# A change to a kernel

A Trainium2 kernel in Tile. Each change is traced through the code before it is run; then its result is given, and at the end why.

## The inputs

From the reference program:

~~~python
D_MODEL = 1024
BATCH = 1
SEQ = 1024
DEPTH = 2
DEC_BATCH = 8
DEC_SEQ = 1
PAST_LEN = 2048
PAGE_SIZE = 128
HEAD_DIM = 64
DILATED_GROUPS = ((128, 1), (512, 4), (2048, 16))
N_DIL = len(DILATED_GROUPS)
HEADS_PER_GROUP = 4
ATT_QKV = N_DIL * HEADS_PER_GROUP * HEAD_DIM
ATT_OUT = HEADS_PER_GROUP * HEAD_DIM
CONV_DIM = D_MODEL - ATT_OUT
CONV_WIDTH = 31
D_IN = 3 * ATT_QKV + 2 * CONV_DIM
D_FF = 4 * D_MODEL
ROT_DIM = HEAD_DIM // 4
ROPE_THETA = 500000.0
BLK = 128
ATT_SCALE = HEAD_DIM ** -0.5
RMS_EPS = 1e-6
LN_EPS = 1e-5
NEG_INF = -1e30
kernel_name = "hybrid_dilated_attn_conformer_decoder_step"
_drawn_inputs = setup_inputs
def setup_inputs(seed: int = 0) -> dict:
    key = jax.random.key(seed)
    ks = jax.random.split(key, 20)
    f32 = jnp.float32
    def nrm(k, shape, scale):
        return jax.random.normal(k, shape, f32) * scale
    def kv_shape(w):
        return (DEPTH, DEC_BATCH, 2, min(w, PAST_LEN), HEADS_PER_GROUP, HEAD_DIM)
    return {
        "x_prompt": nrm(ks[0], (BATCH, SEQ, D_MODEL), 1.0),
        "x_sample": nrm(ks[1], (DEC_BATCH, DEC_SEQ, D_MODEL), 1.0),
        "cache_kv_w128": nrm(ks[2], kv_shape(DILATED_GROUPS[0][0]), 1.0),
        "cache_kv_w512": nrm(ks[3], kv_shape(DILATED_GROUPS[1][0]), 1.0),
        "cache_kv_w2048": nrm(ks[4], kv_shape(DILATED_GROUPS[2][0]), 1.0),
        "state_conv": nrm(ks[5], (DEPTH, DEC_BATCH, CONV_WIDTH - 1, CONV_DIM), 0.5),
        "w_in": nrm(ks[6], (DEPTH, D_MODEL, D_IN), D_MODEL ** -0.5),
        "w_o": nrm(ks[7], (DEPTH, D_MODEL, D_MODEL), D_MODEL ** -0.5),
        "conv_w": nrm(ks[8], (DEPTH, CONV_WIDTH, CONV_DIM), CONV_WIDTH ** -0.5),
        "conv_b": nrm(ks[9], (DEPTH, CONV_DIM), 0.02),
        "conv_ln_g": 1.0 + nrm(ks[10], (DEPTH, CONV_DIM), 0.02),
        "conv_ln_b": nrm(ks[11], (DEPTH, CONV_DIM), 0.02),
        "norm_mix": 1.0 + nrm(ks[12], (DEPTH, D_MODEL), 0.02),
        "norm_ffn": 1.0 + nrm(ks[13], (DEPTH, D_MODEL), 0.02),
        "w_up": nrm(ks[14], (DEPTH, D_MODEL, D_FF), D_MODEL ** -0.5),
        "w_down": nrm(ks[15], (DEPTH, D_FF, D_MODEL), D_FF ** -0.5),
        "norm_final": 1.0 + nrm(ks[16], (D_MODEL,), 0.02),
    }
def setup_inputs(seed=0):
    import zlib
    import numpy as np
    out = dict(_drawn_inputs(seed))
    spreads = {}
    factors = {'conv_ln_g': 3.756, 'conv_ln_b': 4.519, 'norm_final': 8.102, 'norm_ffn': 4.282}
    for name, (base, spread) in spreads.items():
        noise = np.random.default_rng([zlib.crc32(name.encode()), seed]).standard_normal(out[name].shape)
        drawn = base * np.exp(spread * noise) if base else spread * noise
        out[name] = jnp.asarray(drawn.astype(out[name].dtype))
    for name, factor in factors.items():
        out[name] = (out[name] * factor).astype(out[name].dtype)
    return out
~~~

## The kernel

This version passes the check below. Parts that the changes do not touch are left out, as marked.

~~~python
from contextlib import ExitStack, contextmanager, nullcontext
import concourse.bass as bass
import concourse.tile as tile
from concourse import mybir
from concourse._compat import with_exitstack
F32 = mybir.dt.float32
F32R = mybir.dt.float32r
AF = mybir.ActivationFunctionType
ALU = mybir.AluOpType
AX = mybir.AxisListType
PSUM = bass.MemoryType.PSUM
DRAM = bass.MemoryType.DRAM
P = 128
D = 1024
KD = D // P
SEQ = 1024
NB = 8
TOK = SEQ + NB
# ... lines 19 to 21 left out
CD = 768
NCT = CD // P
# ... lines 24 to 27 left out
BANKS = {'mm': 2, 'sc': 2, 'tr': 2, 'pv': 1, 'ln': 1}
CONV_LATER = 1300
RAW = 3
# ... lines 31 to 38 left out
TH = TOK // 2
TQ = TH // 2
# ... lines 41 to 48 left out
SCORES_LATER = 600
# ... lines 50 to 79 left out
):
    nc = tc.nc
    const = ctx.enter_context(tc.tile_pool(name="const", bufs=1))
    wp = ctx.enter_context(tc.tile_pool(name="wp", bufs=1))
    xs = ctx.enter_context(tc.tile_pool(name="xs", bufs=1))
    tp = ctx.enter_context(tc.tile_pool(name="tp", bufs=1))
    dp = ctx.enter_context(tc.tile_pool(name="dp", bufs=1, space=DRAM))
    state = {"piece": 0, "next": 0, "bank": 0, "norm": 1, "lent": []}
    def open_banks(name):
        state["scope"] = ExitStack()
        state["ps"] = state["scope"].enter_context(tc.tile_pool(name=name, bufs=1, space=PSUM, reuse_waits="tile"))
# ... lines 91 to 96 left out
    def bank(tag, name):
        return state["ps"].tile([P, 512], F32, tag=tag, name=name, bufs=BANKS[tag])
# ... lines 99 to 108 left out
    def ps_s(name):
        return state["ps"].tile([P, 2, 256], F32, tag="sc", name=name, bufs=2)
    def ps_t(name):
        return state["ps"].tile([P, 4, P], F32, tag="tr", name=name, bufs=2)
    def ps_o(name):
        return state["ps"].tile([P, 4, P], F32, tag="pv", name=name, bufs=1)
# ... lines 115 to 133 left out
    def later(off):
        tc.cur_priority += off
        yield
        tc.cur_priority -= off
# ... lines 138 to 140 left out
    def load_piece(i, pool, tag, bufs):
        n = state["piece"]
        state["piece"] = n + 1
        raw = pool.tile([P, 2, 256], F32, tag=tag, name=f"raw{i}", bufs=bufs)
# ... lines 145 to 171 left out
    for l in range(DEPTH):
        for b in range(NB):
            for kv in range(2):
                for g, (win, _) in enumerate(GROUPS):
                    n = (win - 1) * 256
                    src = caches[g][l, b, kv].rearrange("t h d -> (t h d)")
                    dst = kvs[g][l, b, kv].rearrange("t h d -> (t h d)")
# ... lines 179 to 195 left out
    def big(name, dt=F32):
        return tp.tile([P, TOK], dt, tag="big", name=name, bufs=3)
    def act(k, name):
        return tp.tile([P, TOK], F32, tag="act", name=name, bufs=NCT) if k < NCT else big(name)
    def spare(name):
        return tp.tile([P, TOK], F32, tag="out", name=name, bufs=2)
    def norm_split(xk, gcol, nm, by_chunks=False):
        xh, xl, acc = [], [], None
        for k in range(KD):
            x = xk(k)
            h = xs.tile([P, TOK], F32R, tag="xh", name=f"xh{nm}_{k}", bufs=8)
            lo = xs.tile([P, TOK], F32R, tag="xl", name=f"xl{nm}_{k}", bufs=8)
            for a, b in ((0, CHUNKS[1][0]), (CHUNKS[1][0], TOK)) if k == 0 and by_chunks else ((0, TOK),):
                nc.scalar.activation(h[:, a:b], x[:, a:b], AF.Copy, scale=gcol(k))
                nc.vector.scalar_tensor_tensor(lo[:, a:b], x[:, a:b], gcol(k), h[:, a:b].bitcast(F32), op0=ALU.mult, op1=ALU.subtract)
            xh.append(h)
            xl.append(lo)
            if acc is None:
                acc = tp.tile([P, TOK], F32, tag="acc", name=f"acc{nm}", bufs=1)
            with later(NORM_LATER):
                if k == 0:
                    nc.scalar.activation(acc, x, AF.Square)
                else:
                    sq = spare(f"sq{nm}_{k}")
# ... lines 220 to 223 left out
    def newton(y, v, t):
        nc.vector.scalar_tensor_tensor(t, y, -0.5, y, op0=ALU.mult, op1=ALU.mult)
        nc.vector.tensor_tensor(t, t, v, op=ALU.mult)
        nc.vector.scalar_tensor_tensor(y, t, 1.5, y, op0=ALU.add, op1=ALU.mult)
    def rstd_from(acc, n, eps, nm, tmp, rounds, bank_of=ps_x, more=()):
# ... lines 229 to 231 left out
        for chunks in rounds:
            p = bank_of(f"rs{nm}{chunks[0][0]}")
            at, m = [], 0
            for lo, w in chunks:
# ... lines 236 to 240 left out
                at.append(m)
# ... lines 242 to 244 left out
            nc.vector.tensor_scalar(v, p[:, :m], 1.0 / n, eps, op0=ALU.mult, op1=ALU.add)
            nc.scalar.activation(y, p[:, :m], AF.Abs_reciprocal_sqrt, scale=1.0 / n, bias=eps_of[eps])
            newton(y, v, t)
            for (lo, w), a in zip(chunks, at):
# ... lines 249 to 252 left out
                nc.scalar.activation(acc[:, lo:lo + w], b[:, :w], AF.Copy)
    def quarter_sums(p, sq, first=True, last=True):
        m = TH // 4
        for q in range(4):
            state["sum"] = nc.tensor.matmul(p[32 * q:32 * q + 32, 0:m], ones[:, 0:32], sq[:, m * q:m * q + m], start=first, stop=last,
                                            tile_position=(0, 32 * q), skip_group_check=True)
    def rstd_sums(acc, a, nm, p, more=()):
# ... lines 260 to 263 left out
    def power(p, nm):
        m = TH // 4
        r = big(f"rh{nm}")
        v, y, t = (r[:, 130 * j:130 * j + m] for j in range(3))
        nc.vector.tensor_scalar(v, p[:, :m], 1.0 / D, 1e-6, op0=ALU.mult, op1=ALU.add)
# ... lines 269 to 271 left out
    def rstd_spread(y, acc, a, bank_of):
        m = TH // 4
        for c in range(2):
            b = bank_of(f"rbh{a}{c}")
            for q in range(2):
                state["sum"] = nc.tensor.matmul(b[:, m * q:m * q + m], spread[:, 2 * c + q, :], y, start=True, stop=True)
            nc.scalar.activation(acc[:, a + TQ * c:a + TQ * c + TQ], b[:, :TQ], AF.Copy)
# ... lines 279 to 284 left out
    def layer(l, x_dram, xin, last):
        nm = f"L{l}"
        xh, xl, rstd, norm_rest = xin
        with ExitStack() as pa:
# ... lines 289 to 291 left out
            def columns():
                rd = dp.tile([TOK], F32, tag="rd", name=f"rd{nm}", bufs=1)
# ... lines 294 to 306 left out
            with tc.issue_after(state["load"].ins):
# ... lines 308 to 310 left out
            c_t = [None] * NCT
# ... lines 312 to 318 left out
            def utmp(name):
                return ap_.tile([P, CW - 1 + SEQ], F32, tag="u", name=name, bufs=2)[:, 0:TOK]
            def fir(l, j, u, c):
                hw = SEQ // 2
                bx = ap_.tile([P, 2, hw + 16], F32, tag="bx", name=f"bx{nm}_{j}", bufs=1)
                b, xs_ = bx[:, 0], bx[:, 1]
                nc.vector.tensor_tensor(xs_[:, 0:hw + 15], u[:, 0:SEQ + 30:2], u[:, 1:SEQ + 30:2], op=ALU.add)
                nc.gpsimd.memset(b[:, 0:1], 0.0)
# ... lines 327 to 339 stand in the diff
                return bx
            def glu(j, pieces):
                gt = big(f"gt{nm}_{j}")
                u = ap_.tile([P, CW - 1 + SEQ], F32, tag="u", name=f"u{nm}_{j}", bufs=2)
                us = ap_.tile([P, NB, CW], F32, tag="us", name=f"us{nm}_{j}", bufs=1)
                nc.sync.dma_start(us[:, :, 0:CW - 1], stateT[l, j])
                nc.gpsimd.memset(u[:, 0:CW - 1], 0.0)
                for f, chunks in ((1, QUARTERS[2:]), (0, QUARTERS[2:]), (1, QUARTERS[:2]), (0, QUARTERS[:2])) if norm_rest and j == 0 \
# ... lines 348 to 351 left out
                    for lo, w in chunks:
                        ps.append(ps_mm(f"glu{nm}_{j}{f}{lo}"))
# ... lines 354 to 357 left out
                    for (lo, w), p in zip(chunks, ps):
                        if f == 1:
                            with later(-min(GATE_SOON, tc.cur_priority)):
                                nc.vector.tensor_tensor(gt[:, lo:lo + w], p[:, :w], rstd[:, lo:lo + w], op=ALU.mult)
                        else:
                            wr = min(w, SEQ - lo)
                            nc.vector.scalar_tensor_tensor(u[:, CW - 1 + lo:CW - 1 + lo + wr], p[:, :wr], 0.5, rstd[:, lo:lo + wr],
                                                           op0=ALU.mult, op1=ALU.mult)
                            if w > wr:
                                nc.vector.scalar_tensor_tensor(us[:, :, CW - 1], p[:, wr:w], 0.5, rstd[:, SEQ:],
                                                               op0=ALU.mult, op1=ALU.mult)
                    if f == 1 and chunks[0][0] == 0:
                        nc.scalar.activation(gt, gt, AF.Tanh, scale=0.5)
                nc.vector.scalar_tensor_tensor(u[:, CW - 1:], gt[:, 0:SEQ], 1.0, u[:, CW - 1:], op0=ALU.add, op1=ALU.mult)
                nc.vector.scalar_tensor_tensor(us[:, :, CW - 1], gt[:, SEQ:], 1.0, us[:, :, CW - 1], op0=ALU.add, op1=ALU.mult)
# ... lines 373 to 376 left out
                with later(CONV_LATER):
                    bx = fir(l, j, u, c)
                    tmp = bx.rearrange("p a b -> p (a b)")[:, 0:NB * CW].rearrange("p (b t) -> p b t", b=NB)
                    nc.vector.tensor_tensor(tmp, us, cwt[:, l, j, :].unsqueeze(1).to_broadcast([P, NB, CW]), op=ALU.mult)
                    nc.vector.tensor_reduce(c[:, SEQ:], tmp, axis=AX.X, op=ALU.add)
                    nc.vector.tensor_scalar(c[:, SEQ:], c[:, SEQ:], prow(l, "cb", j), None, op0=ALU.add)
            def proj(pieces, g, f, name):
                z = big(name)
                for lo, w in QCHUNKS:
# ... lines 386 to 388 left out
                    if g == 0:
                        nc.scalar.activation(z[:, lo:lo + wr], p[:, :wr], AF.Copy)
                    elif g == 1:
                        nc.scalar.activation(z[:, 0:SEQ].rearrange("p (q i) -> p q i", q=4)[:, :, lo // 4:(lo + wr) // 4],
                                             by_group(p[:, :wr], 1), AF.Copy)
                    else:
                        nc.scalar.activation(z[:, 0:SEQ].rearrange("p (r c) -> p r c", r=16)[:, :, lo // 16:(lo + wr) // 16],
                                             by_group(p[:, :wr], 2), AF.Copy)
                    if w > wr:
                        nc.scalar.activation(z[:, SEQ:], p[:, wr:w], AF.Copy)
                return z
            def sample_rows(zz, g, o):
# ... lines 401 to 404 left out
                nc.scalar.activation(z, t[:NB, 0:2, :].rearrange("p a b -> p (a b)"), AF.Copy, scale=rcs)
                return z
            def kv_out(g, n, kv, h0, nh, src):
                o = kvp[g][l, kv, :, h0:h0 + nh, :].rearrange("t h d -> t (h d)")
                if g == 0:
                    if n == 7:
                        nc.scalar.dma_start(o, src)
                elif g == 1:
                    if n % 2 == 1:
                        nc.scalar.dma_start(o.rearrange("(i q) d -> q i d", q=4)[n // 2], src)
                else:
                    nc.scalar.dma_start(o.rearrange("(c r) d -> r c d", r=16)[2 * n:2 * n + 2], src)
            def v_unit(g, pieces):
                zz = [proj(pieces, g, f, f"zv{nm}_{g}{f}") for f in range(2)]
                vt[g] = []
                for n0 in range(0, 8, 2):
# ... lines 421 to 424 left out
                    for i in range(2):
                        n = n0 + i
                        v = ap_.tile([P, 256], F32, tag="v", name=f"v{nm}_{g}{n}", bufs=VB)
                        nc.scalar.activation(v, t[:, i, :], AF.Copy, scale=rc[:, g, n:n + 1])
                        kv_out(g, n, 1, 0, 4, v)
                        vt[g].append(v)
# ... lines 431 to 434 left out
            def rotary(z, cos, sin, tmp):
                two = lambda a: a.rearrange("p n m (s e) -> p n m s e", s=2)
                nc.vector.tensor_tensor(two(tmp), two(z)[:, :, :, ::-1], two(sin), op=ALU.mult)
                nc.vector.tensor_tensor(z, z, cos, op=ALU.mult)
                nc.vector.tensor_tensor(z, z, tmp, op=ALU.add)
            def spread_q(p, zq):
                for b0 in range(0, NB, 4):
# ... lines 442 to 444 left out
                    nc.vector.tensor_tensor(dq, ident[:NB, b0:b0 + 4].unsqueeze(2).to_broadcast([NB, 4, P]),
                                            zq.unsqueeze(1).to_broadcast([NB, 4, P]), op=ALU.mult)
                    qb = ps_x(f"qb{nm}_{p}{b0}")
                    nc.tensor.matmul(qb, ones[:NB, :], dq.rearrange("b c d -> b (c d)"), start=True, stop=True)
                    nc.vector.tensor_tensor(kc, kc, qb.rearrange("p (b d) -> p b d", b=4), op=ALU.mult)
# ... lines 450 to 452 left out
            def qk_unit(g, p, pieces):
# ... lines 454 to 468 left out
                nc.vector.tensor_tensor(prod, z[:, 0:P], z[:, P:256], op=ALU.mult)
# ... lines 470 to 473 left out
                for half in range(2):
                    tq, tk = ps_t(f"tq{nm}_{g}{p}{half}"), ps_t(f"tk{nm}_{g}{p}{half}")
                    for two in range(2):
# ... lines 477 to 483 left out
                        for i in range(2):
                            nc.scalar.activation(st[:, i, :], t[:, i, :], AF.Copy, scale=rc[:, g, n0 + i:n0 + i + 1])
# ... lines 486 to 494 left out
                    nc.scalar.activation(q, tq, AF.Copy, scale=-ASCALE)
                    nc.scalar.activation(kT[:, 4 * half:4 * half + 4, :], tk, AF.Copy)
                    qT.append(q)
                return qT, kT
            def attend(g, p, qT, kT):
                if g not in stat:
                    stat[g] = ap_.tile([P, 8, 8], F32, tag="stat", name=f"stat{nm}_{g}", bufs=2)
                o_t = spare(f"O{nm}_{g}{p}")
                O = o_t[:, 0:SEQ]
                for half in range(2):
                    po = ps_o(f"po{nm}_{g}{p}{half}")
                    for n0 in range(4 * half, 4 * half + 4, 2):
                        tiles = []
                        sh = [ps_s(f"s{nm}_{g}{p}{n0}{h}") for h in range(2)]
                        for i in range(2):
                            n = n0 + i
                            blocks = (n - 1, n) if (g == 0 and n > 0) or (g == 1 and n % 2 == 1) else (n,)
                            tiles.append((n, blocks, P * len(blocks)))
# ... lines 513 to 517 left out
                        for i, (n, blocks, w) in enumerate(tiles):
                            sm = ap_.tile([P, 2, 256], F32, tag="sm", name=f"sm{nm}_{g}{p}{n}", bufs=2)
                            sms.append(sm)
# ... lines 521 to 528 left out
                        for sm, (n, blocks, w) in zip(sms, tiles):
# ... lines 530 to 535 left out
                            nc.scalar.activation(pT[:, :2 * nbk, :], pt[:, :2 * nbk, :], AF.Copy)
# ... lines 537 to 542 left out
                    if g == 0:
                        nc.scalar.activation(O[:, 512 * half:512 * half + 512], po.rearrange("p n t -> p (n t)"), AF.Copy)
                    elif g == 1:
                        nc.scalar.activation(O.rearrange("p (b i q) -> p q b i", b=2, q=4)[:, 2 * half:2 * half + 2],
                                             po.rearrange("p (q b) i -> p q b i", q=2), AF.Copy)
                    else:
                        nc.scalar.activation(by_group(O, 2)[:, 8 * half:8 * half + 8],
                                             po.rearrange("p n (r c) -> p (n r) c", r=2), AF.Copy)
# ... lines 551 to 563 left out
                        else:
                            nc.gpsimd.dma_start(sd.rearrange("(c r) s -> r c s", r=16)[2 * n:2 * n + 2], stat[g][:, n, :])
                    nc.gpsimd.dma_start(mst[:, g - 1], sd.rearrange("(n p) s -> p n s", p=P))
            def sample_scores(g):
                dil = GROUPS[g][1]
                for b in range(0, NB, 2):
                    kc = ap_.tile([P, 2, 256], F32, tag="kvc", name=f"kc{nm}_{g}{b}", bufs=2)
                    qb = ap_.tile([P, 2, 256], F32, tag="kvc", name=f"qb{nm}_{g}{b}", bufs=2)
# ... lines 572 to 578 stand in the diff
            mst = ap_.tile([P, 2, 8, 8], F32, tag="mst", name=f"mst{nm}")
            def sample_softmax():
                pt = ps_t(f"sT{nm}")
                for g in range(3):
                    nc.tensor.transpose(pt[:32, g, :], srow[:, g, :], ident)
                sT = ap_.tile([32, 3, P], F32, tag="sm", name=f"sTs{nm}", bufs=2)
                nc.vector.tensor_copy(sT, pt[:32, 0:3, :])
# ... lines 586 to 588 left out
                nc.vector.tensor_tensor(dg, pn[:32, 0, 0:12].rearrange("p (h g) -> p g h", g=3),
                                        sel[:, NB:].unsqueeze(1).to_broadcast([32, 3, 4]), op=ALU.mult)
# ... lines 591 to 595 left out
                nc.vector.tensor_scalar(sm[:, 2:3], sm[:, 0:1], sm[:, 1:2], -ASCALE, op0=ALU.max, op1=ALU.mult)
# ... lines 597 to 600 left out
                nc.vector.tensor_scalar(sT, sT, sm[:, 6:7], None, op0=ALU.mult)
                nc.vector.tensor_scalar(sn, sn, sm[:, 6:7], None, op0=ALU.mult)
# ... lines 603 to 608 left out
                nc.vector.tensor_tensor(dg, sn.unsqueeze(1).to_broadcast([32, 4, 3]),
                                        sel[:, NB:].unsqueeze(2).to_broadcast([32, 4, 3]), op=ALU.mult)
# ... lines 611 to 615 left out
            def sample_values(pk_s, pn_s):
                vacc = []
                for g in range(3):
                    for i in range(2):
# ... lines 620 to 622 left out
                        else:
                            vc = utmp(f"vc{nm}_{g}{i}")[:, 0:SEQ].rearrange("p (b h d) -> p b h d", b=4, h=4)
                            vacc.append(vc)
# ... lines 626 to 628 left out
                        nc.vector.tensor_tensor(v3, v3, pk_s[:, g, 16 * i:16 * i + 16].unsqueeze(2).to_broadcast([P, 16, HD]),
                                                op=ALU.mult)
# ... lines 631 to 633 left out
                for g in range(3):
                    vn = ap_.tile([NB, 4, HD], F32, tag="kvc", name=f"vnew{nm}_{g}", bufs=2)
                    nc.gpsimd.dma_start(vn.rearrange("p h d -> p (h d)"), vdram[g])
                    nc.vector.tensor_tensor(vn, vn, pn_s[:, :, g:g + 1].to_broadcast([NB, 4, HD]), op=ALU.mult)
# ... lines 638 to 650 left out
            def merge(p):
# ... lines 652 to 659 left out
                for g in range(3):
                    nc.vector.tensor_tensor(ww[:, g], top[g], mx, op=ALU.subtract)
                nc.scalar.activation(ww, ww, AF.Exp, scale=-1.0)
                nc.vector.tensor_tensor(dn, ww[:, 0], den[0], op=ALU.mult)
                for g in (1, 2):
                    nc.vector.tensor_tensor(t, ww[:, g], den[g], op=ALU.mult)
                    nc.vector.tensor_tensor(dn, dn, t, op=ALU.add)
                nc.vector.reciprocal(dn, dn)
                for g in range(3):
                    nc.vector.tensor_tensor(ww[:, g], ww[:, g], dn, op=ALU.mult)
                for g in (0, 2, 1):
# ... lines 671 to 675 left out
                    for half in range(2):
# ... lines 677 to 679 left out
                        nc.scalar.activation(wb, ww[:, g, 4 * half:4 * half + 4, :].unsqueeze(3).to_broadcast([P, 4, 2, HD]),
                                             AF.Copy)
                        for i in range(4):
                            nc.tensor.transpose(pw[:, i, :], wb[:, i].rearrange("p h d -> p (h d)"), ident)
                        nc.vector.tensor_tensor(O[:, cs], O[:, cs], pw.rearrange("p a b -> p (a b)"), op=ALU.mult)
                        if g > 0:
                            nc.vector.tensor_tensor(att[p][:, cs], att[p][:, cs], O[:, cs], op=ALU.add)
            def conv_norm():
                acc = tp.tile([P, TOK], F32, tag="acc", name=f"lnacc{nm}", bufs=1)
                nc.vector.tensor_tensor(acc, c_t[0], c_t[1], op=ALU.add)
                for j in range(2, NCT):
                    nc.vector.tensor_tensor(acc, acc, c_t[j], op=ALU.add)
                for lo, w in CHUNKS:
                    p = ps_x(f"mu{nm}_{lo}")
                    nc.tensor.matmul(p[:, :w], ones, acc[:, lo:lo + w], start=True, stop=True)
                    nc.vector.tensor_scalar(acc[:, lo:lo + w], p[:, :w], 1.0 / CD, None, op0=ALU.mult)
                for j in range(NCT):
                    nc.vector.tensor_tensor(c_t[j], c_t[j], acc, op=ALU.subtract)
# ... lines 698 to 780 left out
        state["scope"].close()
        with ExitStack() as pb:
# ... lines 783 to 787 left out
            def parts_of(op, name):
                out = []
                for i in range(2):
                    if op in ("t3", "b11", "t2", "t1", "b12"):
                        hl = [xs.tile([P, TOK], F32R, tag=t, name=f"{op}{t}{name}{i}", bufs=8) for t in ("xh", "xl")]
                    else:
                        hl = [bp.tile([P, TOK], F32R, tag=t, name=f"{op}{t}{name}{i}", bufs=6) for t in ("oh", "ol")]
                    out.append(tuple(t.rearrange("p (k t) -> p k t", k=2) for t in hl))
                return out
            def held(ids):
                h, lo = (bp.tile([P, TOK], F32R, tag=t, name=f"{t}w{ids[0]}", bufs=6) for t in ("oh", "ol"))
                out = []
                for j, i in enumerate(ids):
                    raw = load_piece(i, wp, "raw", RAW)
                    hv, lv = (t[:, 512 * j:512 * j + 512].rearrange("p (a b) -> p a b", a=2) for t in (h, lo))
                    nc.scalar.activation(hv, raw, AF.Copy)
                    nc.vector.tensor_tensor(lv, raw, hv.bitcast(F32), op=ALU.subtract)
                    out.append((hv, lv))
                return out
            def block(out, f, pieces, parts, first, last):
                for q in range(2):
                    for k, (h, lo_t) in enumerate(parts):
                        wh, wl = (t[:, k % 2, P * f:P * f + P] for t in pieces[k // 2])
                        h, lo_t = (t[:, TQ * q:TQ * q + TQ] for t in (h, lo_t))
                        o = out[:, q, 0:TQ]
                        nc.tensor.matmul(o, wh, h, start=first and k == 0, stop=False, skip_group_check=True)
                        nc.tensor.matmul(o, wh, lo_t, start=False, stop=False, skip_group_check=True)
                        state["mm"] = nc.tensor.matmul(o, wl, h, start=False, stop=last and k == len(parts) - 1, skip_group_check=True)
            i0 = state["next"]
            with later(-min(PIECE_SOON, tc.cur_priority)):
                last_un = [piece_at(i) for i in (i0, i0 + 1, i0 + 2)]
                last_att, first_att = piece_at(i0 + 6), piece_at(i0 + 3)
            with later(-min(GROUP_SOON, tc.cur_priority)):
                w_att = [first_att, *held((i0 + 4, i0 + 5)), last_att]
                w0 = {"a11": held((base, base + 1)), "a21": held((base + 4, base + 5))}
            acc = tp.tile([P, TOK], F32, tag="acc", name=f"accf{nm}", bufs=1)
            class Norm:
                def __init__(self, a):
                    self.a, self.sq, self.n = a, [], 0
                def take(self, k):
# ... lines 828 to 834 left out
                    sq = spare(f"sqf{nm}{k}{self.a}")[:, 0:TH]
                    nc.scalar.activation(sq, xk, AF.Square)
                    if self.n > KD - 2 and not self.a:
                        self.sq.append(sq)
# ... lines 839 to 843 left out
                def spread(self):
                    b, m = pair("pa" if self.a else "pb", f"rbf{nm}{self.a}"), TH // 4
                    for q in range(4):
                        state["sum"] = nc.tensor.matmul(b[:, q // 2, m * (q % 2):m * (q % 2) + m], spread[:, q, :], self.y, start=True,
                                                        stop=True, skip_group_check=True)
                    nc.scalar.activation(acc[:, self.a:self.a + TH].rearrange("p (q n) -> p q n", q=2), b[:, :, 0:TQ], AF.Copy)
                def scale(self, ks):
                    for k in ks:
                        xk = x[k][:, self.a:self.a + TH]
                        mm = nc.vector.scalar_tensor_tensor(xk, xk, prow(l, "ffn", k), acc[:, self.a:self.a + TH], op0=ALU.mult, op1=ALU.mult)
# ... lines 854 to 857 left out
            def add_to(k, a, p):
                xo = x[k][:, a:a + TH].rearrange("p (q n) -> p q n", q=2)
                with later(-min(LAST_SOON, tc.cur_priority)):
                    return nc.vector.tensor_tensor(xo, xo, p[:, :, 0:TQ], op=ALU.add)
            def projection(t, beside=(), scaling=()):
# ... lines 863 to 876 left out
                        beside[f]()
                for f in range(2):
                    block(out[f], f, w_att[3:], cat(range(2), a), False, True)
                    take(6 + f, out[f])
                for un in range(3):
                    for f in range(2):
                        p = pair(("pb", "pa", "pb")[un], f"wa{nm}{t}{un}{f}")
# ... lines 884 to 898 stand in the diff
            projection(0)
            nc.scalar.activation(first_table, x[0][:, 0:1], AF.Abs_reciprocal_sqrt)
            scales = [lambda k=k: norms[0].scale((k,)) for k in range(KD)]
            projection(1, (norms[0].sums, norms[0].spread),
                       (*scales[4:], *splits("b21", b21), *scales[:4], *splits("b11", b11)))
            with later(-min(GROUP_SOON, tc.cur_priority)):
                w0 |= {"a12": [piece_at(base + 2), piece_at(base + 3)], "a22": [piece_at(base + 6), piece_at(base + 7)]}
            c0 = {}
            def first_chunk(t, beside={}):
                names = ("f11", "f21") if t == 0 else ("f12", "f22")
                out = {}
                o = ("b21", "b11") if t == 0 else ("b22", "b12")
                steps = [(names[i % 2], blk, o[i // 2], f) for i, blk in enumerate(("a12", "a22", "a11", "a21")) for f in range(2)]
                if t == 0:
                    steps = [steps[i] for i in (0, 1, 2, 4, 5, 3, 6, 7)]
                for n, blk, op, f in steps:
                    first = (n, f) not in out
                    if first:
                        out[n, f] = pair("pa" if n[1:2] == "1" else "pb", f"{n}u{nm}{f}")
                    parts = [(h[:, k, :], lo_t[:, k, :]) for h, lo_t in ops[op] for k in range(2)]
                    with tc.issue_after(state["mm"].ins) if t == 0 else nullcontext():
                        block(out[n, f], f, w0[blk], parts, first, not first)
                    if (n, blk, f) in beside:
                        beside[n, blk, f]()
                    if not first:
                        if f == 0:
                            c0[n] = (tp.tile([P, TOK], F32, tag="acc", name=f"f21{nm}_0", bufs=1) if n == "f21" else
# ... lines 926 to 932 stand in the diff
                with tc.issue_after(state["mm"].ins):
                    emit()
                state["mm"] = state["sum"]
            first_chunk(0, {("f11", "a11", 0): lambda: tied(norms[1].sums), ("f11", "a11", 1): lambda: tied(norms[1].spread)})
            order = InOrder()
            scales = [lambda k=k: norms[1].scale((k,)) for k in range(KD)]
            for emit in (*scales[4:], *splits("b22", b22), *scales[:4], *splits("b12", b12)):
                order(emit)
            first_chunk(1)
            o = ops["t2"] = parts_of("t2", f"U{nm}")
            ops["t1"] = None
            for i in range(4):
                nc.vector.tensor_tensor(b11(i), b12(i), b11(i), op=ALU.subtract)
            for i in range(2):
                t2 = big(f"t2{nm}_{i}").rearrange("p (k t) -> p k t", k=2)
# ... lines 948 to 961 stand in the diff
                    raw[blk] = [load_piece(idx(blk, i), *((wp, "raw", RAW) if blk == "a12" else (bp, "rawb", 7))) for i in range(2)]
# ... lines 963 to 969 stand in the diff
                    elif step == "s4" and order is LAST:
                        todo = []
                    else:
                        return
                    if (step == "s4") == (order is LAST):
# ... lines 975 to 981 stand in the diff
                        load(blk)
                for blk, op in order:
                    with later(-min(SUMS_SOON if early and blk == "s2" else GROUP_SOON, tc.cur_priority)):
                        sums(blk)
                    with later(-min(GROUP_SOON, tc.cur_priority)):
                        w = [split_piece(raw[blk][i], f"{blk}{name}{i}") for i in range(2)]
                        if (blk,) in beside:
                            beside[blk,]()
                    tag, first, last = {"a12": ("d", True, True), "a11": ("a", True, False), "s2": ("a", False, False),
# ... lines 991 to 993 left out
                    for q, f in ((0, 0), (0, 1), (1, 0), (1, 1)) if by_quarters else ((0, 0), (1, 0), (0, 1), (1, 1)):
# ... lines 995 to 999 left out
                        with tc.issue_after(beside["last"][-1].ins) if beside.get("last") else nullcontext():
                            for k in range(4):
                                wh, wl = (t[:, k % 2, P * f:P * f + P] for t in w[k // 2])
                                h, lo_t = (t[:, k % 2, TQ * q:TQ * q + TQ] for t in ops[op][k // 2])
                                o = out[:, q, 0:TQ]
# ... lines 1005 to 1009 left out
                        if by_quarters:
                            with later(-LAST_SOON):
                                beside["ending"](lambda: drain(blk, f, q, out[:, q, 0:TQ]))
                            if (blk, q, f) in beside:
                                beside[blk, q, f]()
                        elif q == 1:
                            with later(-LAST_SOON if order is LAST else 0):
                                drain(blk, f, None, out[:, :, 0:TQ])
# ... lines 1018 to 1020 left out
            fd = [dp.tile([7, P, TOK], F32, tag=f"fd{g}", name=f"fd{nm}_{g}", bufs=1) for g in range(NG)]
            at = {op: i for i, (_, op) in enumerate(PRODUCTS)}
            two = lambda t: t.rearrange("p (f q n) -> p f q n", f=2, q=2)
            def fold(g, c):
                t = {n: big(f"{n}f{nm}_{g}") for n in ("t3", "t2", "t4")}
                t["t1"], t["b11"], t["b21"], t["b22"] = c["f12"], c["f11"], c["f21"], c["f22"]
                for o, a, b in (("t3", "b22", "t1"), ("t1", "t1", "b11"), ("t2", "b22", "t1"), ("t4", "b21", "t2")):
                    nc.vector.tensor_tensor(t[o], t[a], t[b], op=ALU.subtract)
# ... lines 1029 to 1031 left out
            for g in range(1, NG):
                c = {}
                def drain(step, f, _, p, g=g, c=c):
                    def room(n):
                        if f == 0:
                            c[n] = tp.tile([P, TOK], F32, tag="act", name=f"{n}{nm}_{g}", bufs=NCT)
                        return two(c[n])[:, f]
                    def square(n):
                        if f == 1:
                            nc.vector.scalar_tensor_tensor(c[n], c[n], 0.0, c[n], op0=ALU.max, op1=ALU.mult)
# ... lines 1042 to 1045 left out
                    if step == "a12":
                        nc.scalar.activation(room("f11"), p, AF.Copy)
                    elif step == "a11":
                        add("f11")
                    elif step == "s2":
                        nc.scalar.activation(room("f12"), p, AF.Copy)
                    elif step == "s1":
                        nc.scalar.activation(room("f22"), p, AF.Copy)
                    elif step == "s3":
                        add("f22")
                    elif step == "s4":
                        add("f12")
                    else:
                        nc.scalar.activation(room("f21"), p, AF.Relu)
                        if f == 1:
                            nc.scalar.activation(c["f21"], c["f21"], AF.Square)
                group(f"U{nm}_{g}", lambda blk, i, g=g: base + 16 * g + {"a11": 0, "a12": 2, "a21": 4, "a22": 6}[blk] + i, drain, early=g == 1)
                fold(g, c)
            y = []
            for k in range(KD):
                t = act(k, f"y{nm}_{k}")
                nc.scalar.dma_start(t, x_scr[:, k, :])
                y.append(t)
            for c in range(NG // 2):
                ops.clear()
                for _, op in PRODUCTS:
                    o = ops[op] = parts_of(op, f"D{nm}_{c}")
                    for i in range(2):
                        h, lo_t = o[i]
                        nc.gpsimd.dma_start(lo_t.rearrange("p k t -> p (k t)").bitcast(F32), fd[2 * c + i][at[op]])
                        if op not in ("b22", "t4"):
                            nc.scalar.activation(h, lo_t.bitcast(F32), AF.Copy)
                            nc.vector.tensor_tensor(lo_t, lo_t.bitcast(F32), h.bitcast(F32), op=ALU.subtract)
                def last_operands():
                    for op in ("b22", "t4"):
                        for h, lo_t in ops[op]:
                            nc.scalar.activation(h, lo_t.bitcast(F32), AF.Copy)
                            with tc.issue_after(state["lo"].ins):
                                nc.vector.tensor_tensor(lo_t, lo_t.bitcast(F32), h.bitcast(F32), op=ALU.subtract)
                for u in range(2):
                    def drain(step, f, q, p, u=u):
# ... lines 1087 to 1091 left out
                        for m, t in {"a12": ((0, 0),), "a11": ((0, 0),), "s2": ((0, 1),), "s1": ((1, 1),), "s3": ((1, 1),),
# ... lines 1093 to 1095 left out
                    group(f"D{nm}_{c}{u}", lambda blk, i, c=c, u=u: base + 16 * (2 * c + i) + 8 + 4 * u
                          + {"a11": 0, "a12": 1, "a21": 2, "a22": 3}[blk], drain,
                          *((LAST, last.steps(y, pair)) if c == NG // 2 - 1 and u == 1 else
                            (PRODUCTS, {("s1",): last_operands} if u == 0 else {})))
            state["next"] = base + 16 * NG
        if l < DEPTH - 1:
            open_banks(f"ps{l + 1}")
    early = []
# ... lines 1104 to 1114 left out
    class Last:
        def __init__(self, l):
            self.l = l
        def steps(self, y, pair):
# ... lines 1119 to 1246 left out
    for l in range(DEPTH):
        src = (lambda k: xT[:, k, :]) if l == 0 else (lambda k: x_scr[:, k, :])
# ... lines 1249 to 1253 left out
def _constants(np):
# ... lines 1255 to 1263 left out
    t2 = 16 * (i % 64)[:, None] + 2 * n[None, :] + (i // 64)[:, None]
# ... lines 1265 to 1273 left out
    return masks, rope, np.ascontiguousarray(rope_s), np.eye(P, dtype=np.float32), sel, np.ascontiguousarray(sel[:, 0:NB].T)
# ... lines 1275 to 1308 left out
def _build(arrays):
# ... lines 1310 to 1312 left out
    ins = [nc.dram_tensor(f"in_{i}_dram", a.shape, mybir.dt.from_np(a.dtype), kind="ExternalInput").ap()
# ... lines 1314 to 1335 left out
~~~

## The check

Each version is built for the chip and then run in the instruction-level simulator with its race detector on. The run must end, and the outputs must be finite and agree with the reference within bounds. A version can fail by a data race, a semaphore race, a deadlock, NaN or inf, wrong values, a read of memory that it has not written, or a refusal by the build. The simulator fills memory that was never written with NaN and refuses most reads of bytes that still belong to an earlier tile. Tile gives a tile its slot at its first write; tiles of one tag take their slots in the order in which the code first writes them, while other ready work may be reordered; a deadlock over slots is found when the kernel is built.

## Change 1, to the kernel above

~~~diff
--- before.py
+++ after.py
@@ -327,13 +327,14 @@
                 runs = ((c[:, 0:hw], 16, lambda m: u[:, 30 - 2 * m:30 - 2 * m + SEQ:2], lambda m: cwt[:, l, j, 30 - 2 * m:31 - 2 * m]),
                         (b[:, 1:hw + 1], 15, lambda m: u[:, 31 - 2 * m:30 - 2 * m + SEQ:2], lambda m: cwt[:, l, j, 29 - 2 * m:30 - 2 * m]),
                         (c[:, hw:SEQ], 16, lambda m: xs_[:, 15 - m:15 - m + hw], lambda m: hsum[:, l, j, m:m + 1]))
+                steps = state["steps"] = []
                 for (dst, taps, src, tap), bs in zip(runs, (prow(l, "cb", j), None, cb2[:, l, j:j + 1])):
                     if bs is None:
                         nc.scalar.activation(dst, src(0), AF.Copy, scale=tap(0))
                     else:
                         nc.scalar.activation(dst, src(0), AF.Identity, scale=tap(0), bias=bs)
                     for m in range(1, taps):
-                        nc.vector.scalar_tensor_tensor(dst, src(m), tap(m), dst, op0=ALU.mult, op1=ALU.add)
+                        steps.append(nc.vector.scalar_tensor_tensor(dst, src(m), tap(m), dst, op0=ALU.mult, op1=ALU.add))
                 nc.vector.tensor_tensor(c[:, hw:SEQ], c[:, hw:SEQ], c[:, 0:hw], op=ALU.subtract)
                 nc.vector.tensor_tensor(c[:, hw:SEQ], c[:, hw:SEQ], b[:, 1:hw + 1], op=ALU.subtract)
                 nc.vector.tensor_tensor(c[:, 0:hw], c[:, 0:hw], b[:, 0:hw], op=ALU.add)
@@ -572,7 +573,7 @@
                     nc.sync.dma_start(kc, caches[g][l, b:b + 2, 0].rearrange("b (i s) h d -> i s b (h d)", s=dil)[:, 0])
                     nc.gpsimd.dma_start(qb.rearrange("p b d -> p (b d)"),
                                         qdram[g][b:b + 2, :].rearrange("b d -> (b d)").unsqueeze(0).to_broadcast([P, 512]))
-                    with later(SCORES_LATER):
+                    with later(SCORES_LATER), tc.issue_after(state["steps"][5 + 6 * b].ins):
                         nc.vector.tensor_tensor(kc, kc, qb, op=ALU.mult)
                         nc.vector.tensor_reduce(srow[:, g, 4 * b:4 * b + 8], kc.rearrange("p b (h d) -> p (b h) d", d=HD),
                                                 axis=AX.X, op=ALU.add)
@@ -884,15 +885,16 @@
                         block(p, f, w_att[un:un + 1], cat(range(2), a), True, True)
                         take(2 * un + f, p)
             ops = {}
-            def splits(op, src):
+            def splits(op, src, behind=None):
                 o = ops[op] = parts_of(op, f"U{nm}")
                 def split(i):
                     h, lo_t = (t[:, i % 2, :] for t in o[i // 2])
-                    nc.scalar.activation(h, src(i), AF.Copy)
+                    with tc.issue_after(behind.ins) if behind else nullcontext():
+                        nc.scalar.activation(h, src(i), AF.Copy)
                     return nc.vector.tensor_tensor(lo_t, src(i), h.bitcast(F32), op=ALU.subtract)
                 return [lambda i=i: split(i) for i in range(4)]
-            def split_tokens(op, src):
-                for split in splits(op, src):
+            def split_tokens(op, src, behind=None):
+                for split in splits(op, src, behind):
                     split()
             b11, b12 = (lambda i: x[i][:, 0:TH]), (lambda i: x[i][:, TH:])
             b21, b22 = (lambda i: x[4 + i][:, 0:TH]), (lambda i: x[4 + i][:, TH:])
@@ -926,7 +928,7 @@
                                      spare(f"f11{nm}_0") if n == "f11" else
                                      tp.tile([P, TOK], F32, tag="act", name=f"{n}{nm}_0", bufs=NCT))
                         o = c0[n].rearrange("p (f q n) -> p f q n", f=2, q=2)[:, f]
-                        nc.scalar.activation(o, out[n, f][:, :, 0:TQ], AF.Relu)
+                        state["read"] = nc.scalar.activation(o, out[n, f][:, :, 0:TQ], AF.Relu)
                         if f:
                             nc.scalar.activation(c0[n], c0[n], AF.Square)
             def tied(emit):
@@ -948,14 +950,14 @@
                 for j in range(2):
                     nc.vector.tensor_tensor(t2[:, j, :], b22(2 * i + j), b11(2 * i + j), op=ALU.subtract)
                 nc.scalar.activation(o[i][0], t2, AF.Copy)
-                nc.vector.tensor_tensor(o[i][1], t2, o[i][0].bitcast(F32), op=ALU.subtract)
+                t2_read = nc.vector.tensor_tensor(o[i][1], t2, o[i][0].bitcast(F32), op=ALU.subtract)
                 for j in range(2):
-                    nc.vector.tensor_tensor(b21(2 * i + j), b21(2 * i + j), t2[:, j, :], op=ALU.subtract)
+                    t2_read = nc.vector.tensor_tensor(b21(2 * i + j), b21(2 * i + j), t2[:, j, :], op=ALU.subtract)
             split_tokens("t1", b11)
             for i in range(4):
                 nc.vector.tensor_tensor(b12(i), b22(i), b12(i), op=ALU.subtract)
-            split_tokens("t3", b12)
-            split_tokens("t4", b21)
+            split_tokens("t3", b12, state["read"])
+            split_tokens("t4", b21, state["read"])
             def group(name, idx, drain, order=PRODUCTS, beside={}, early=False):
                 raw, w = {}, {}
                 def load(blk):
@@ -963,7 +965,7 @@
                 def sums(step):
                     if step == "s2":
                         for n in ("s1", "s2"):
-                            t = tp.tile([P, TOK], F32, tag="act", name=f"{n}{name}", bufs=NCT) if early else spare(f"{n}{name}")
+                            t = big(f"{n}{name}") if early and n == "s2" else spare(f"{n}{name}")
                             raw[n] = [t[:, 512 * i:512 * i + 512].rearrange("p (a b) -> p a b", a=2) for i in range(2)]
                         todo = [("s1", "a21", "a22", ALU.add), ("s2", "s1", "a11", ALU.subtract), ("s3", "a11", "a21", ALU.subtract)]
                         raw["s3"], raw["s4"] = raw["a21"], raw["s2" if order is LAST else "a12"]
@@ -975,7 +977,8 @@
                         todo.append(("s4", "a12", "s2", ALU.subtract))
                     for o, a, b, op in todo:
                         for i in range(2):
-                            nc.vector.tensor_tensor(raw[o][i], raw[a][i], raw[b][i], op=op)
+                            with tc.issue_after(t2_read.ins) if early and o == "s2" else nullcontext():
+                                nc.vector.tensor_tensor(raw[o][i], raw[a][i], raw[b][i], op=op)
                 banks = {}
                 with later(-min(GROUP_SOON, tc.cur_priority)):
                     for blk in ("a12", "a11", "a21", "a22"):
~~~

### Trace

1. Hunks in order.
 - `fir`: `state["steps"]` collects the VectorE tap instructions; no buffer changes.
 - `sample_scores`: the two VectorE instructions on `kc`, `qb` (tag `kvc`, 2 slots) and `srow` gain an order edge to `state["steps"][5 + 6 * b]`.
 - - `splits`, `split_tokens`: an optional `behind` edge on the ScalarE copy into `h` (tag `xh` or `oh`).
 - `first_chunk`: `state["read"]` keeps the ScalarE Relu that reads a PSUM pair and writes `c0[n]`.
 - `t2` block: `t2_read` keeps a VectorE instruction. The `t3` and `t4` splits get `behind=state["read"]`.
 - `sums("s2")`: in the early group `s1` moves from tag `act` (6 slots) to `out` (2), and `s2` from `act` to `big` (3).
 - The `s2` subtractions of the early group get an edge to `t2_read`.

2. Is the index into `steps` in range? The runs have 16, 15 and 16 taps, and `range(1, taps)` appends 15 + 14 + 15 = 44 entries. `b` takes 0, 2, 4, 6, so the indices are 5, 17, 29, 41, all below 44. Which `fir` precedes each `sample_scores` is in omitted lines.

3. Can the `kvc` edge form a cycle? Its target is an earlier traced VectorE instruction on `u`, `xs_`, `b` and `c`. None of those operands is `kc`, `qb` or `srow`, and the edge only holds back later multiplies. The call order is omitted, so nothing printed shows a cycle here.

4. Do the new edges lose data ordering? `issue_after` adds edges on the named instruction's engine. `state["read"]` is ScalarE and the copy inside the block is ScalarE; `t2_read` and the sums are both VectorE. The reads and writes of `h`, `lo_t`, `raw` remain tracked by tile accesses. No wait is removed and no operand changes its memory. The race question closes.

5. Do the moved sums have the right shape? `spare` and `big` both give `[P, TOK]` F32 with TOK 1032, and the views use columns 0 to 1023 in two pieces of 512. `s1` is written whole from `a21 + a22` before `s2` reads it. The names and bytes match.

6. Can `s1` and `s2` get slots? `f11` of group 0 sits in `out`, leaving the other slot for `s1`. `s2` follows the two `t2` tiles in `big`; where `fold` for group 0 is called is omitted, but its three `big` tiles would be dropped after their stores. In group 1 `s2` is read by its split and by `s4 = a12 - s2`, both before `fold(g, c)`. These moves themselves show no cycle.

7. Which instruction is `state["read"]` when `t3` is split? `first_chunk(1)` runs the blocks a12, a22, a11, a21 over f = 0, 1, with names alternating `f12`, `f22`. The Relu occurs only on the second visit: `f12` f=0, f=1 at a11, then `f22` f=0, f=1 at a21. The last assignment is the Relu of `f22`, f=1.

8. What does that Relu need? `c0["f12"]` and `c0["f22"]` are `tp.tile(..., tag="act", bufs=NCT)`, six slots. Their first writes are Relus at f=0. They need two `act` slots, and every f=1 Relu follows the f=0 write into the same tile.

9. Who holds `act` at that time? The allocation of `x` lies in an omitted line. The printed helper `act(k, name)` gives tiles 0 to 5 tag `act` and tiles 6 and 7 tag `big`. It is used for the eight `y` tiles, which are loaded from `x_scr`, and it is the only printed `tp` arrangement that fits eight TOK-wide residual tiles. The placement of `f11` in `out` and `f21` in `acc` in the first chunk, rather than in `act`, agrees with `act` being full of `x[0]` to `x[5]`. On this reading six of six slots are held.

10. When are `x[0]` to `x[5]` released? `b12(i)` is `x[i][:, TH:]` for i = 0 to 3. It is rewritten by `b12(i) = b22(i) - b12(i)` and then read by `split_tokens("t3", b12, ...)`. So each of `x[0]` to `x[3]` has its last reader in the `t3` split. `b21(i)` is `x[4 + i][:, 0:TH]` and is read by `split_tokens("t4", b21, ...)`, so `x[4]` and `x[5]` end in the `t4` split. The `t1` split reads only the first halves of `x[0]` to `x[3]` and releases none.

11. Was this order legal before the change? Yes: the `t3` copies had no tie to the Relu. Tile could run the `t3` and `t4` splits first, release `x` tiles, and then give `f12` and `f22` their slots. The PSUM pairs simply held their sums meanwhile, since the splits need no TensorE work. That reordering is what the passing version would need.

12. What does the edge do? For i = 0: the ScalarE copy of `t3` must come after the Relu of `f22`, f=1. That Relu comes after the first write of `f22`, which needs an `act` slot, behind `f12` in the tag. A slot needs the release of one of `x[0]` to `x[5]`. The release of `x[0]` needs the `t3` split, whose VectorE subtraction reads `h`, written by that same copy. Trips i = 1, 2, 3 repeat it. The `t4` split carries the same edge, so `x[4]` and `x[5]` offer no way out. The cycle is closed: copy, Relu, slot, release, copy.

13. Could a different slot help? `f12` and `f22` name tag `act` explicitly, and removing `s1` and `s2` from that tag frees nothing, since those were first written later. With six `x` tiles live, no slot is free for the Relu.

14. Weighing: the index, engines, shapes and data tracking hold. The edge from the `t3` and `t4` copies to the Relu forms a slot cycle on every schedule, given the reading of `x` in step 9. The only doubt is the omitted allocation of `x`. The forecast is a deadlock over `act` slots found at the build.

Verdict before the run: it deadlocks (chance of passing: 17 in 100).

### Result

The version deadlocked.

~~~text
DeadlockException: Deadlock detected!
Tile raw109_7492 (needed by I-7493, InstDMACopy from kernel.py::145) is waiting for a slot of tag 'rawb' of pool 'B0' (bufs=7); all of that tag's slots are held by raw108_7490, raw92_7026, raw93_7028, raw96_7031, raw97_7033, raw98_7036, raw99_7038.
Tile raw111_7487 (needed by I-7488, InstDMACopy from kernel.py::145) is waiting for a slot of tag 'raw' of pool 'wp' (bufs=3); all of that tag's slots are held by raw110_7485, raw94_7021, raw95_7024.
Tile f12L0_0_6857 (needed by I-6858, InstActivation from kernel.py::931) is waiting for a slot of tag 'act' of pool 'tp' (bufs=6); all of that tag's slots are held by xL0_0_5403, xL0_1_5411, xL0_2_5419, xL0_3_5427, xL0_4_5435, xL0_5_5443.
Tile pdUL0_10_7049 (needed by I-7050, InstMatmult from kernel.py::1008) is waiting for a slot of tag 'pb' of pool 'pf0' (bufs=2); all of that tag's slots are held by f22uL00_6783, f22uL01_6808.
Tile paUL0_10_7110 (needed by I-7111, InstMatmult from kernel.py::1008) is waiting for a slot of tag 'pa' of pool 'pf0' (bufs=2); all of that tag's slots are held by f12uL00_6733, f12uL01_6758.
If the tiles on a line above must be live at the same time, raise bufs= for their tag or give some of them another tag.
  line 1327, in kernel: nc = _build(arrays)
  line 1319, in _build: with tile.TileContext(nc, schedule_with_timeline_sim=True) as tc:
~~~

## Trying a fix

Step 12 found it: `f12L0_0` waits for tag `act`, whose 6 slots `xL0_0` to `xL0_5` hold, while the `t3` copies wait behind a later Relu. A repair must free two `act` slots first; dropping only the `t3` edge frees four and keeps the `t4` edge.

~~~diff
--- before.py
+++ after.py
@@ -957,5 +957,5 @@
             for i in range(4):
                 nc.vector.tensor_tensor(b12(i), b22(i), b12(i), op=ALU.subtract)
-            split_tokens("t3", b12, state["read"])
+            split_tokens("t3", b12)
             split_tokens("t4", b21, state["read"])
             def group(name, idx, drain, order=PRODUCTS, beside={}, early=False):
~~~

The `t3` splits can now end `x[0]` to `x[3]`, which leaves four `act` slots for `f12` and `f22`. The Relus then run and the `t4` copies follow them. The remaining risk is tag `big`: `s2` now queues there, likely behind the three `fold` tiles of group 0, which need one of `x[6]` and `x[7]` released by the `t4` split. That chain appears to run forward only, so a pass is likely. Chance of passing: 83 in 100.

The patched version passed the check.

The run confirms that dropping the `t3` edge cures the fault for the check; the patched version was not run on a chip. It gives up the hold on the `t3` copies and keeps it on `t4`. "A repair must free two `act` slots first" is too strong: moving `f12` and `f22` to another tag is another place to mend. The placing of `x[6]` and `x[7]` in `big` rests on left-out lines.

## Why change 1 failed

The rule is that an order edge may not hold back the last reader of a tile whose slot the edge's target needs, unless enough other tiles of that tag can be released without waiting for the edge's target. It comes from Tile's slots: a tile takes one at its first write, and a full tag gives one only when a tile in it is released. Before the change nothing tied the `t3` and `t4` copies to the Relu, so the splits could run first and release the `x` tiles.

On a chip. The build stops while the instructions are being ordered, so no program exists and nothing reaches a chip.

The trace in hindsight. The forecast was right for the right cause. Steps 7 to 10 and 12 decided it: the last value of `state["read"]`, the six `x` tiles in `act`, and the edge that keeps each from release. Step 9 rested on left-out lines, and the message confirms it. Step 6 left `fold` for group 0 open; the patched version passes with `s1` in `out` and `s2` in `big`, so these moves close no cycle there.

Step 10's releases agree with the code: the `t1` split frees none. The passing run fits this, since freeing the `t3` split lets `x[0]` to `x[3]` go while the `t4` edge stays.

Step 4 is false in "no operand changes its memory", since `s1` and `s2` move to other tags, as step 1 says. Step 3 is false in "the edge only holds back later multiplies": it also holds back the `tensor_reduce` into `srow`. Step 11 is false in "the splits need no TensorE work": `b11`, `b12`, `t2` and `t1` fill the eight `xh` slots, and `b21`, `b22` and the held `a11` and `a21` fill the six `oh` slots, so the `t3` and `t4` tiles wait for matmuls of `first_chunk(1)`. Those matmuls need the PSUM pairs and not the Relus of `f12` and `f22`, so the step's conclusion stands.

To carry over. When an order edge makes an instruction wait for one whose output needs a slot, directly or through an earlier tile of the tag, list the tiles that hold that tag. Check that enough of them can be released without waiting for the edge's target; here the `t4` edge may stay, because four others go free.
